# A change to a kernel

A Trainium2 kernel in Tile. Each change is traced through the code before it is run; then its result is given, and at the end why.

## The inputs

From the reference program:

~~~python
D_MODEL = 1024
BATCH = 1
SEQ = 512
DEPTH = 1
DEC_BATCH = 1
DEC_SEQ = 256
PAST_LEN = 128
HEAD_DIM = 64
N_HEADS_A = 8
N_HEADS_B = 4
N_HEADS_TOTAL = N_HEADS_A + N_HEADS_B
DILATED_BRANCHES = ((128, 1), (512, 4), (2048, 16))
A_WIDTH = N_HEADS_A * HEAD_DIM
B_QK_WIDTH = N_HEADS_B * 2 * HEAD_DIM
B_V_WIDTH = N_HEADS_B * 2 * HEAD_DIM
IN_WIDTH = 3 * A_WIDTH + 2 * B_QK_WIDTH + B_V_WIDTH
MIX_WIDTH = A_WIDTH + B_V_WIDTH
NUM_BUCKETS = 32
MAX_DISTANCE = 1024
Q_BLOCK = 128
N_KEYS = 128
N_EXPERTS = N_KEYS * N_KEYS
PEER_HEADS = 8
D_KEY = 256
D_KEY_HALF = D_KEY // 2
PEER_TOPK = 16
TOKEN_CHUNK = 128
NORM_EPS = 1e-6
NEG_INF = -1e30
ATTN_SCALE = HEAD_DIM ** -0.5
kernel_name = 'hymba_dilated_diff_peer_encoder'
_drawn_inputs = setup_inputs
def setup_inputs(seed: int = 0) -> dict:
    key = jax.random.key(seed)
    ks = jax.random.split(key, 20)
    f32 = jnp.float32
    def gain(k, shape):
        return 1.0 + 0.01 * jax.random.normal(k, shape, f32)
    return {
        'x_prompt': jax.random.normal(ks[0], (BATCH, SEQ, D_MODEL), f32),
        'x_sample': jax.random.normal(ks[1], (DEC_BATCH, DEC_SEQ, D_MODEL), f32),
        'rel_bias': 0.1 * jax.random.normal(ks[2], (NUM_BUCKETS, N_HEADS_TOTAL), f32),
        'attn_norm_g': gain(ks[3], (DEPTH, D_MODEL)),
        'w_in': jax.random.normal(ks[4], (DEPTH, D_MODEL, IN_WIDTH), f32) * D_MODEL ** -0.5,
        'q_norm_a': gain(ks[5], (DEPTH, HEAD_DIM)),
        'k_norm_a': gain(ks[6], (DEPTH, HEAD_DIM)),
        'q_norm_b': gain(ks[7], (DEPTH, HEAD_DIM)),
        'k_norm_b': gain(ks[8], (DEPTH, HEAD_DIM)),
        'lambda_q1': 0.1 * jax.random.normal(ks[9], (DEPTH, HEAD_DIM), f32),
        'lambda_k1': 0.1 * jax.random.normal(ks[10], (DEPTH, HEAD_DIM), f32),
        'lambda_q2': 0.1 * jax.random.normal(ks[11], (DEPTH, HEAD_DIM), f32),
        'lambda_k2': 0.1 * jax.random.normal(ks[12], (DEPTH, HEAD_DIM), f32),
        'diff_norm_g': gain(ks[13], (DEPTH, 2 * HEAD_DIM)),
        'w_out': jax.random.normal(ks[14], (DEPTH, MIX_WIDTH, D_MODEL), f32) * MIX_WIDTH ** -0.5,
        'ffn_norm_g': gain(ks[15], (DEPTH, D_MODEL)),
        'peer_w_q': jax.random.normal(ks[16], (DEPTH, D_MODEL, PEER_HEADS * D_KEY), f32) * D_MODEL ** -0.5,
        'peer_sub_keys': jax.random.normal(ks[17], (DEPTH, 2, N_KEYS, D_KEY_HALF), f32) * D_KEY_HALF ** -0.5,
        'peer_u': jax.random.normal(ks[18], (DEPTH, N_EXPERTS, D_MODEL), f32) * D_MODEL ** -0.5,
        'peer_v': jax.random.normal(ks[19], (DEPTH, N_EXPERTS, D_MODEL), f32) * D_MODEL ** -0.5,
    }
def setup_inputs(seed=0):
    import zlib
    import numpy as np
    out = dict(_drawn_inputs(seed))
    spreads = {}
    factors = {'attn_norm_g': 6.214,
     'q_norm_a': 8.0,
     'k_norm_a': 8.0,
     'q_norm_b': 8.0,
     'k_norm_b': 8.0,
     'lambda_q1': 7.3,
     'lambda_k1': 8.0,
     'diff_norm_g': 8.0,
     'ffn_norm_g': 8.0,
     'peer_w_q': 4.334,
     'peer_sub_keys': 4.288,
     'peer_u': 4.779,
     'peer_v': 4.278,
     'lambda_q2': 8.0,
     'lambda_k2': 8.0}
    for name, (base, spread) in spreads.items():
        noise = np.random.default_rng([zlib.crc32(name.encode()), seed]).standard_normal(out[name].shape)
        drawn = base * np.exp(spread * noise) if base else spread * noise
        out[name] = __import__('jax').numpy.asarray(drawn.astype(out[name].dtype))
    for name, factor in factors.items():
        out[name] = (out[name] * factor).astype(out[name].dtype)
    return out
~~~

## The kernel

This version passes the check below.

~~~python
import math
from contextlib import ExitStack
import numpy as np
import concourse.bass as bass
import concourse.tile as tile
from concourse import mybir
from concourse._compat import with_exitstack
F32 = mybir.dt.float32
F32R = mybir.dt.float32r
U32 = mybir.dt.uint32
AF = mybir.ActivationFunctionType
OP = mybir.AluOpType
AX = mybir.AxisListType
PSUM = bass.MemoryType.PSUM
DRAM = bass.MemoryType.DRAM
P = 128
D = 1024
DC = D // P
HD = 64
NHA = 8
NHB = 4
NH = NHA + NHB
TOPK = 16
PH = 8
NK = 128
NPK = PH * TOPK
EPS = 1e-6
SPAN = 512
NREL = 2 * SPAN
LAM0 = 0.8 - 0.6 * math.exp(-0.3 * 0)
SEQS = ((0, 4), (4, 2))
NT = 6
DENSE = 4
@with_exitstack
def tile_kernel(ctx, tc, xs_in, relb, onehot, logm, g1, w_in, gqk, lamv, gdiff, w_out, g2, g2row,
                w_q, skT, uT, uv, out_p, out_s, dbg=None):
    nc = tc.nc
    V, S, G, T = nc.vector, nc.scalar, nc.gpsimd, nc.tensor
    def f(ap):
        return ap.bitcast(F32)
    const = ctx.enter_context(tc.tile_pool(name="const", bufs=1))
    dram = ctx.enter_context(tc.tile_pool(name="dram", bufs=1, space=DRAM))
    def mm3(ps, ah, al, bh, bl, start, stop):
        T.matmul(ps, ah, bh, start=start, stop=False)
        T.matmul(ps, ah, bl, start=False, stop=False)
        T.matmul(ps, al, bh, start=False, stop=stop)
    ident = const.tile([P, P], F32, name="ident")
    G.memset(ident, 0.0)
    G.affine_select(out=ident, in_=ident, compare_op=OP.not_equal, fill=1.0, base=0,
                    pattern=[[-1, P]], channel_multiplier=1)
    iota_r = const.tile([P, P], F32, name="iota_r")
    G.iota(iota_r, pattern=[[1, P]], base=0, channel_multiplier=0, allow_small_or_imprecise_dtypes=True)
    mhalf = const.tile([P, 32], F32, name="mhalf")
    V.memset(mhalf, -0.5)
    g1c = const.tile([P, DC], F32, name="g1c")
    nc.sync.dma_start(g1c, g1)
    g2c = const.tile([P, DC], F32, name="g2c")
    nc.sync.dma_start(g2c, g2)
    gqk_c = const.tile([P, 4], F32, name="gqk_c")
    nc.sync.dma_start(gqk_c, gqk)
    gd_c = const.tile([P, 1], F32, name="gd_c")
    nc.sync.dma_start(gd_c, gdiff)
    V.tensor_scalar(gd_c, gd_c, 1.0 - LAM0, None, op0=OP.mult)
    gq_c = const.tile([P, 2], F32, name="gq_c")
    for m in range(2):
        V.tensor_scalar(gq_c[:, m:m + 1], gqk_c[:, 2 * m:2 * m + 1], HD ** -0.5, None, op0=OP.mult)
    lamc = const.tile([P, 1], F32, name="lamc")
    bias_d = dram.tile([NH, P, NREL], F32, name="bias_d")
    x1_d = [dram.tile([P, D], F32, name=f"x1_d{t}") for t in range(NT)]
    with tc.tile_pool(name="setup", bufs=1) as sp, tc.tile_pool(name="setup_ps", bufs=2, space=PSUM) as pp:
        lv = sp.tile([P, 4, HD], F32, name="lv")
        nc.sync.dma_start(lv, bass.AP(tensor=lamv.tensor, offset=lamv.offset, ap=[[0, P], [HD, 4], [1, HD]]))
        lsum = sp.tile([P, 2], F32, name="lsum")
        lscr = sp.tile([P, 2, HD], F32, name="lscr")
        V.tensor_tensor(lscr[:, 0], lv[:, 0], lv[:, 1], op=OP.mult)
        V.tensor_tensor(lscr[:, 1], lv[:, 2], lv[:, 3], op=OP.mult)
        V.tensor_reduce(lsum, lscr, axis=AX.X, op=OP.add)
        S.activation(lsum, lsum, AF.Exp)
        V.tensor_tensor(lamc, lsum[:, 0:1], lsum[:, 1:2], op=OP.subtract)
        V.tensor_scalar(lamc, lamc, LAM0, None, op0=OP.add)
        rb = sp.tile([32, NH], F32, name="rb")
        nc.sync.dma_start(rb, relb)
        oh = sp.tile([32, NREL], F32, name="oh")
        nc.sync.dma_start(oh, onehot)
        lm = sp.tile([NH, NREL], F32, name="lm")
        nc.sync.dma_start(lm, logm)
        bsum = sp.tile([NH, NREL], F32, name="bsum")
        for m in range(2):
            pb = pp.tile([P, 512], F32, name="pb")
            T.matmul(pb[:NH], rb, oh[:, m * 512:(m + 1) * 512], start=True, stop=True)
            V.tensor_tensor(bsum[:, m * 512:(m + 1) * 512], pb[:NH], lm[:, m * 512:(m + 1) * 512], op=OP.add)
        nc.sync.dma_start(bias_d, bsum[:, None, :].to_broadcast([NH, P, NREL]))
    front = ctx.enter_context(ExitStack())
    ps_mm = front.enter_context(tc.tile_pool(name="ps_mm", bufs=2, space=PSUM))
    ps_o = front.enter_context(tc.tile_pool(name="ps_o", bufs=2, space=PSUM))
    ps_tr = front.enter_context(tc.tile_pool(name="ps_tr", bufs=2, space=PSUM))
    ps_pl = front.enter_context(tc.tile_pool(name="ps_pl", bufs=2, space=PSUM))
    def split(hi, lo, raw, low=None):
        S.copy(hi, raw)
        (low or G).tensor_tensor(lo, raw, f(hi), op=OP.subtract)
    def norm_transpose(xt, gcol, dst_hi, dst_lo, c0, pool, xs_out=None):
        ss = pool.tile([P, 1], F32, name="ss")
        scr = pool.tile([P, D], F32, name="nscr")
        S.activation(scr, xt, AF.Square, accum_out=ss)
        ms = pool.tile([P, 1], F32, name="ms")
        V.tensor_scalar(ms, ss, 1.0 / D, EPS, op0=OP.mult, op1=OP.add)
        rs = pool.tile([P, 1], F32, name="rs")
        G.tensor_tensor(rs, ms, mhalf[:, :1], op=OP.pow)
        xs = xs_out if xs_out is not None else scr
        V.tensor_scalar(xs, xt, rs, None, op0=OP.mult)
        for h in range(2):
            pt = ps_tr.tile([P, 512], F32, name="pt")
            for k in range(4):
                T.transpose(pt[:, k * P:(k + 1) * P], xs[:, (4 * h + k) * P:(4 * h + k + 1) * P], ident)
            for k in range(4):
                d = 4 * h + k
                S.activation(dst_hi[:, d, c0:c0 + P], pt[:, k * P:(k + 1) * P], AF.Copy, scale=gcol[:, d:d + 1])
                V.scalar_tensor_tensor(dst_lo[:, d, c0:c0 + P], pt[:, k * P:(k + 1) * P], gcol[:, d:d + 1],
                                       f(dst_hi[:, d, c0:c0 + P]), op0=OP.mult, op1=OP.subtract)
    seq_of = [(0, t) for t in range(4)] + [(1, t) for t in range(2)]
    at = front.enter_context(ExitStack())
    projp = at.enter_context(tc.tile_pool(name="projp", bufs=1))
    proj = projp.tile([P, NT, 6, 512], F32, name="proj")
    hrs = projp.tile([P, NT, 4, 8], F32, name="hrs")
    xtp = front.enter_context(ExitStack())
    xtpool = xtp.enter_context(tc.tile_pool(name="xtp", bufs=1))
    xT = [[xtpool.tile([P, DC, n * P], F32R, name=f"xT{m}{i}") for i in range(2)]
          for m, (_, n) in enumerate(SEQS)]
    with tc.tile_pool(name="inp", bufs=2) as ip, tc.tile_pool(name="wst", bufs=1) as wp:
        for t in range(NT):
            xt = ip.tile([P, D], F32, name="xt")
            nc.sync.dma_start(xt, xs_in[t * P:(t + 1) * P, :])
            m, tt = seq_of[t]
            norm_transpose(xt, g1c, xT[m][0], xT[m][1], tt * P, ip)
        for nb in range(6):
            wh, wl = [], []
            for hf in range(2):
                raw = wp.tile([P, 4, 512], F32, name="wraw", bufs=2)
                nc.sync.dma_start(raw, w_in[hf * 512:(hf + 1) * 512, nb * 512:(nb + 1) * 512]
                                  .rearrange("(k p) n -> p k n", p=P))
                h_ = wp.tile([P, 4, 512], F32R, name="wh", bufs=3)
                l_ = wp.tile([P, 4, 512], F32R, name="wl", bufs=3)
                for k in range(4):
                    split(h_[:, k], l_[:, k], raw[:, k])
                wh.append(h_)
                wl.append(l_)
            for t in range(NT):
                m, tt = seq_of[t]
                cs = slice(tt * P, (tt + 1) * P)
                ps = ps_mm.tile([P, 512], F32, name="pmm")
                for d in range(DC):
                    mm3(ps, xT[m][0][:, d, cs], xT[m][1][:, d, cs], wh[d // 4][:, d % 4], wl[d // 4][:, d % 4],
                        d == 0, d == DC - 1)
                S.copy(proj[:, t, nb], ps)
                if nb in (2, 5):
                    continue
                qb = nb if nb < 2 else nb - 1
                sq = ip.tile([P, 8, HD], F32, name="sq")
                S.activation(sq.rearrange("p h d -> p (h d)"), ps, AF.Square)
                hs = ip.tile([P, 8], F32, name="hs")
                V.tensor_reduce(hs, sq, axis=AX.X, op=OP.add)
                V.tensor_scalar(hs, hs, 1.0 / HD, EPS, op0=OP.mult, op1=OP.add)
                G.tensor_tensor(hrs[:, t, qb], hs, mhalf[:, :8], op=OP.pow)
    xtp.close()
    mixs = ctx.enter_context(ExitStack())
    mixp = mixs.enter_context(tc.tile_pool(name="mixp", bufs=1, side="right"))
    mixT = [mixp.tile([P, DC, n * P], F32, name=f"mixT{m}") for m, (_, n) in enumerate(SEQS)]
    with tc.tile_pool(name="att", bufs=2) as ap_, tc.tile_pool(name="att1", bufs=1) as ap1:
        def qk_planes(t0, n, blk, col, gq, gk):
            qh = ap_.tile([P, 512], F32R, name="qh", bufs=4)
            kh = ap_.tile([P, 512], F32R, name="kh", bufs=4)
            kl = ap_.tile([P, 512], F32R, name="kl", bufs=4)
            w = n * P
            pq = ps_pl.tile([P, 512], F32, name="pl")
            pk = ps_pl.tile([P, 512], F32, name="pl")
            for pd, b, e in ((pq, blk, V), (pk, blk + 1, G)):
                qb = b if b < 2 else b - 1
                dup = ap_.tile([P, 4, 2, HD], F32, name=f"dup{b % 3}")
                e.tensor_tensor(dup[:, :n], proj[:, t0:t0 + n, b, None, col:col + HD].to_broadcast([P, n, 2, HD]),
                                hrs[:, t0:t0 + n, qb, col // HD, None, None].to_broadcast([P, n, 2, HD]), op=OP.mult)
                for i in range(n):
                    T.transpose(pd[:, i * P:(i + 1) * P], dup[:, i].rearrange("p a d -> p (a d)"), ident)
            S.activation(kh[:, :w], pk[:, :w], AF.Copy, scale=gk)
            V.scalar_tensor_tensor(kl[:, :w], pk[:, :w], gk, f(kh[:, :w]), op0=OP.mult, op1=OP.subtract)
            S.activation(qh[:, :w], pq[:, :w], AF.Copy, scale=gq)
            V.scalar_tensor_tensor(qh[HD:, :w], pq[HD:, :w], gq[HD:], f(qh[HD:, :w]), op0=OP.mult, op1=OP.subtract)
            return qh, kh, kl
        def probs(planes, q, n, toe):
            qh, kh, kl = planes
            w = n * P
            ps = ps_mm.tile([P, 512], F32, name="pmm")
            T.matmul(ps[:, :w], qh[:, q * P:(q + 1) * P], kh[:, :w], start=True, stop=False)
            T.matmul(ps[:, :w], qh[:, q * P:(q + 1) * P], kl[:, :w], start=False, stop=True)
            sc = ap_.tile([P, 512], F32, name="sc", bufs=4)
            mx = ap_.tile([P, 1], F32, name="mx", bufs=8)
            V.tensor_tensor_reduce(sc[:, :w], ps[:, :w], toe[:, 384 - P * q:384 - P * q + w], -1.0, 3.0e38,
                                   OP.add, OP.min, mx)
            pr = ap_.tile([P, 512], F32, name="pr", bufs=4)
            sm = ap_.tile([P, 1], F32, name="sm", bufs=8)
            S.activation(pr[:, :w], sc[:, :w], AF.Exp, bias=mx, scale=-1.0, accum_out=sm)
            rc = ap_.tile([P, 1], F32, name="rc", bufs=8)
            V.reciprocal(rc, sm)
            return pr, rc
        def transpose_probs(pr, q, n):
            pth = ap_.tile([P, 4, P], F32R, name="pth", bufs=4)
            ptl = ap_.tile([P, 4, P], F32R, name="ptl", bufs=4)
            pt = ps_tr.tile([P, 512], F32, name="pt")
            for k in range(n):
                T.transpose(pt[:, k * P:(k + 1) * P], pr[:, k * P:(k + 1) * P], ident)
            ptv = pt[:, :n * P].rearrange("p (k q) -> p k q", q=P)
            S.copy(pth[:, :n], ptv)
            V.tensor_tensor(ptl[:, :n], ptv, f(pth[:, :n]), op=OP.subtract)
            return pth, ptl
        def toeplitz(h):
            toe = ap_.tile([P, 896], F32, name="toe")
            nc.sync.dma_start(toe, bass.AP(tensor=bias_d.tensor, offset=bias_d.offset + h * P * NREL + 127,
                                           ap=[[NREL - 1, P], [1, 896]]))
            return toe
        for m, (t0, n) in enumerate(SEQS):
            w = n * P
            vh = ap1.tile([P, 4, 512], F32R, tag="vh", name="vah")
            vl = ap1.tile([P, 4, 512], F32R, tag="vl", name="val")
            for i in range(n):
                split(vh[:, i], vl[:, i], proj[:, t0 + i, 2])
            for pair in range(4):
                for hh in range(2):
                    h = 2 * pair + hh
                    po = ps_o.tile([P, 512], F32, name="pmm")
                    toe = toeplitz(h)
                    planes = qk_planes(t0, n, 0, h * HD, gq_c[:, 0:1], gqk_c[:, 1:2])
                    for q in range(n):
                        pr, rc = probs(planes, q, n, toe)
                        pn = ap_.tile([P, 512], F32, name="pn", bufs=4)
                        G.tensor_scalar(pn[:, :w], pr[:, :w], rc, 1.0, op0=OP.mult, op1=OP.mult)
                        pth, ptl = transpose_probs(pn, q, n)
                        vc = slice(pair * P, (pair + 1) * P)
                        for k in range(n):
                            mm3(po[:, q * P:(q + 1) * P], vh[:, k, vc], vl[:, k, vc], pth[:, k], ptl[:, k],
                                k == 0, k == n - 1)
                    hs = slice(hh * HD, (hh + 1) * HD)
                    S.copy(mixT[m][hs, pair, :w], po[hs, :w])
            bh = ap1.tile([P, 4, 512], F32R, tag="vh", name="vbh")
            bl = ap1.tile([P, 4, 512], F32R, tag="vl", name="vbl")
            for i in range(n):
                split(bh[:, i], bl[:, i], proj[:, t0 + i, 5])
            for h in range(NHB):
                toe = toeplitz(NHA + h)
                pl1 = qk_planes(t0, n, 3, (2 * h) * HD, gq_c[:, 1:2], gqk_c[:, 3:4])
                pl2 = qk_planes(t0, n, 3, (2 * h + 1) * HD, gq_c[:, 1:2], gqk_c[:, 3:4])
                po = ps_o.tile([P, 512], F32, name="pmm")
                for q in range(n):
                    p1, r1 = probs(pl1, q, n, toe)
                    p2, r2 = probs(pl2, q, n, toe)
                    pn = ap_.tile([P, 512], F32, name="pn", bufs=4)
                    G.tensor_scalar(pn[:, :w], p2[:, :w], r2, lamc, op0=OP.mult, op1=OP.mult)
                    V.scalar_tensor_tensor(pn[:, :w], p1[:, :w], r1, pn[:, :w], op0=OP.mult, op1=OP.subtract)
                    pth, ptl = transpose_probs(pn, q, n)
                    qs = slice(q * P, (q + 1) * P)
                    for k in range(n):
                        mm3(po[:, qs], pth[:, k], ptl[:, k], bh[:, k, h * P:(h + 1) * P],
                            bl[:, k, h * P:(h + 1) * P], k == 0, k == n - 1)
                pov = po[:, :w].rearrange("p (q d) -> p q d", d=P)
                sq = ap_.tile([P, 4, P], F32, name="osq")
                S.activation(sq[:, :n].rearrange("p q d -> p (q d)"), po[:, :w], AF.Square)
                hs = ap_.tile([P, 4], F32, name="ohs")
                V.tensor_reduce(hs[:, :n], sq[:, :n], axis=AX.X, op=OP.add)
                V.tensor_scalar(hs[:, :n], hs[:, :n], 1.0 / P, EPS, op0=OP.mult, op1=OP.add)
                hr = ap_.tile([P, 4], F32, name="ohr")
                G.tensor_tensor(hr[:, :n], hs[:, :n], mhalf[:, :n], op=OP.pow)
                on = ap_.tile([P, 4, P], F32, name="on")
                V.tensor_tensor(on[:, :n], pov, hr[:, :n, None].to_broadcast([P, n, P]), op=OP.mult)
                pt = ps_tr.tile([P, 512], F32, name="pt")
                for q in range(n):
                    T.transpose(pt[:, q * P:(q + 1) * P], on[:, q], ident)
                S.activation(mixT[m][:, 4 + h, :w], pt[:, :w], AF.Copy, scale=gd_c)
    at.close()
    late = ctx.enter_context(tc.tile_pool(name="late", bufs=1, side="left"))
    x2T = [[late.tile([P, DC, n * P], F32R, name=f"x2T{m}{i}") for i in range(2)] for m, (_, n) in enumerate(SEQS)]
    x2 = [late.tile([P, D], F32, name=f"x2_{t}") for t in range(NT)]
    if dbg is not None and "mix" in dbg:
        for m, (t0, n) in enumerate(SEQS):
            nc.sync.dma_start(dbg["mix"][:, :, t0 * P:(t0 + n) * P], mixT[m])
    with tc.tile_pool(name="outp", bufs=2) as op_, tc.tile_pool(name="wo", bufs=1) as wp:
        g2b = op_.tile([P, D], F32, name="g2b", bufs=1)
        nc.sync.dma_start(g2b, bass.AP(tensor=g2row.tensor, offset=g2row.offset, ap=[[0, P], [1, D]]))
        oh_ = wp.tile([P, DC, D], F32R, name="woh")
        ol_ = wp.tile([P, DC, D], F32R, name="wol")
        for d in range(DC):
            raw = op_.tile([P, D], F32, name="woraw")
            nc.sync.dma_start(raw, w_out[d * P:(d + 1) * P, :])
            split(oh_[:, d], ol_[:, d], raw)
        for t in range(NT):
            m, tt = seq_of[t]
            cs = slice(tt * P, (tt + 1) * P)
            xt = op_.tile([P, D], F32, name="xt2", bufs=1)
            nc.sync.dma_start(xt, xs_in[t * P:(t + 1) * P, :])
            x1 = op_.tile([P, D], F32, name="x1")
            mh = op_.tile([P, DC, P], F32R, name="mh", bufs=1)
            ml = op_.tile([P, DC, P], F32R, name="ml", bufs=1)
            split(mh, ml, mixT[m][:, :, cs])
            for h in range(2):
                hs = slice(h * 512, (h + 1) * 512)
                ps = ps_mm.tile([P, 512], F32, name="pmm")
                for d in range(DC):
                    mm3(ps, mh[:, d], ml[:, d], oh_[:, d, hs], ol_[:, d, hs],
                        d == 0, d == DC - 1)
                V.tensor_tensor(x1[:, hs], ps, xt[:, hs], op=OP.add)
            nc.sync.dma_start(x1_d[t], x1)
            norm_transpose(x1, g2c, x2T[m][0], x2T[m][1], tt * P, op_, xs_out=x2[t])
            G.tensor_tensor(x2[t], x2[t], g2b, op=OP.mult)
    if dbg is not None and "x1" in dbg:
        for t in range(NT):
            nc.sync.dma_start(dbg["x1"][t * P:(t + 1) * P], x1_d[t])
    mixs.close()
    eidx = [late.tile([P, NPK], U32, name=f"eidx{t}") for t in range(NT)]
    gate = [late.tile([P, NPK], F32, name=f"gate{t}") for t in range(NT)]
    with tc.tile_pool(name="rt1", bufs=1) as rp1:
      with tc.tile_pool(name="rt", bufs=2) as rp:
        sk = [rp1.tile([P, 2, P], F32R, name=f"sk{i}") for i in range(2)]
        skr = rp1.tile([P, 2, P], F32, name="skr")
        nc.sync.dma_start(skr, skT.rearrange("z k n -> k z n"))
        split(sk[0], sk[1], skr)
        tv = [rp1.tile([P, PH, 2, TOPK], F32, name=f"tv{t}") for t in range(NT)]
        ti = [rp1.tile([P, PH, 2, TOPK], U32, name=f"ti{t}") for t in range(NT)]
        for wb in range(8):
            raw = rp.tile([P, DC, 256], F32, name="wqraw")
            nc.sync.dma_start(raw, w_q[:, wb * 256:(wb + 1) * 256].rearrange("(k p) n -> p k n", p=P))
            qh_ = rp.tile([P, DC, 256], F32R, name="wqh")
            ql_ = rp.tile([P, DC, 256], F32R, name="wql")
            for d in range(0, DC, 2):
                split(qh_[:, d:d + 2], ql_[:, d:d + 2], raw[:, d:d + 2])
            for pz in (2 * wb, 2 * wb + 1):
                p_, z = divmod(pz, 2)
                ws = slice(z * P, (z + 1) * P)
                qT = {}
                for m, (t0, n) in enumerate(SEQS):
                    w = n * P
                    ps = ps_mm.tile([P, 512], F32, name="pmm")
                    for d in range(DC):
                        mm3(ps[:, :w], qh_[:, d, ws], ql_[:, d, ws], x2T[m][0][:, d], x2T[m][1][:, d],
                            d == 0, d == DC - 1)
                    hh = rp.tile([P, 512], F32R, name=f"qTh{m}")
                    ll = rp.tile([P, 512], F32R, name=f"qTl{m}")
                    S.copy(hh[:, :w], ps[:, :w])
                    V.tensor_tensor(ll[:, :w], ps[:, :w], f(hh[:, :w]), op=OP.subtract)
                    pt = ps_tr.tile([P, 512], F32, name="pt")
                    for i in range(n):
                        cs = slice(i * P, (i + 1) * P)
                        mm3(pt[:, cs], hh[:, cs], ll[:, cs], sk[0][:, z], sk[1][:, z], True, True)
                    sc = rp.tile([P, 4, NK], F32, name=f"sc{m}", bufs=4)
                    S.copy(sc[:, :n].rearrange("p t k -> p (t k)"), pt[:, :w])
                    for i in range(n):
                        t = t0 + i
                        a, b = tv[t][:, p_, z, 0:8], tv[t][:, p_, z, 8:16]
                        s2 = rp.tile([P, NK], F32, name="s2", bufs=3)
                        V.max(a, sc[:, i])
                        V.max_index(ti[t][:, p_, z, 0:8], a, sc[:, i])
                        V.match_replace(s2, a, sc[:, i], -3.0e38)
                        V.max(b, s2)
                        V.max_index(ti[t][:, p_, z, 8:16], b, s2)
      with tc.tile_pool(name="rt2", bufs=2) as rp:
        for t in range(NT):
            cand = rp.tile([P, PH, TOPK, TOPK], F32, name="cand")
            G.tensor_tensor(cand, tv[t][:, :, 0, :, None].to_broadcast([P, PH, TOPK, TOPK]),
                            tv[t][:, :, 1, None, :].to_broadcast([P, PH, TOPK, TOPK]), op=OP.add)
            best = rp.tile([P, PH, TOPK], F32, name="best")
            pos = rp.tile([P, PH, TOPK], U32, name="pos")
            for p_ in range(PH):
                cf = cand[:, p_].rearrange("p a b -> p (a b)")
                a, b = best[:, p_, 0:8], best[:, p_, 8:16]
                V.max(a, cf)
                V.max_index(pos[:, p_, 0:8], a, cf)
                c2 = rp.tile([P, 256], F32, name="c2", bufs=3)
                V.match_replace(c2, a, cf, -3.0e38)
                V.max(b, c2)
                V.max_index(pos[:, p_, 8:16], b, c2)
            g_ = gate[t].rearrange("p (a b) -> p a b", b=TOPK)
            V.tensor_tensor(g_, best, best[:, :, 0:1].to_broadcast([P, PH, TOPK]), op=OP.subtract)
            S.activation(gate[t], gate[t], AF.Exp)
            gs = rp.tile([P, PH], F32, name="gs")
            V.tensor_reduce(gs, g_, axis=AX.X, op=OP.add)
            gr = rp.tile([P, PH], F32, name="gr")
            V.reciprocal(gr, gs)
            V.tensor_tensor(g_, g_, gr[:, :, None].to_broadcast([P, PH, TOPK]), op=OP.mult)
            tif = rp.tile([P, PH, 2, TOPK], F32, name="tif")
            V.tensor_copy(tif, ti[t])
            kk = rp.tile([P, 2, PH, TOPK], U32, name="kk")
            V.tensor_scalar(kk[:, 0], pos, 4, None, op0=OP.logical_shift_right)
            V.tensor_scalar(kk[:, 1], pos, 15, None, op0=OP.bitwise_and)
            kf = rp.tile([P, 2, PH, TOPK], F32, name="kf")
            V.tensor_copy(kf, kk)
            ij = rp.tile([P, 2, PH, TOPK], F32, name="ij")
            for z in range(2):
                eq = rp.tile([P, PH, TOPK, TOPK], F32, name="eq")
                V.tensor_tensor(eq, kf[:, z, :, :, None].to_broadcast([P, PH, TOPK, TOPK]),
                                iota_r[:, None, None, :TOPK].to_broadcast([P, PH, TOPK, TOPK]), op=OP.is_equal)
                G.tensor_tensor(eq, eq, tif[:, :, z, None, :].to_broadcast([P, PH, TOPK, TOPK]), op=OP.mult)
                V.tensor_reduce(ij[:, z], eq, axis=AX.X, op=OP.add)
            ef = rp.tile([P, NPK], F32, name="ef")
            V.scalar_tensor_tensor(ef, ij[:, 0].rearrange("p a b -> p (a b)"), float(NK),
                                   ij[:, 1].rearrange("p a b -> p (a b)"), op0=OP.mult, op1=OP.add)
            V.tensor_copy(eidx[t], ef)
    if dbg is not None and "eidx" in dbg:
        for t in range(NT):
            nc.sync.dma_start(dbg["eidx"][t * P:(t + 1) * P], eidx[t])
            nc.sync.dma_start(dbg["gate"][t * P:(t + 1) * P], gate[t])
    front.close()
    with tc.tile_pool(name="ga", bufs=2) as gp:
        for t in range(NT):
            acc = gp.tile([P, D], F32, name="acc")
            nc.sync.dma_start(acc, x1_d[t])
            for b in range(0, NPK, 4):
                rows = []
                h = gp.tile([P, 4], F32, name="h", bufs=4)
                wgt = gp.tile([P, 4], F32, name="wgt", bufs=4)
                for k in range(4):
                    r = gp.tile([P, 2 * D], F32, name="row", bufs=9)
                    G.indirect_dma_start(out=r, out_offset=None, in_=uv,
                                         in_offset=bass.IndirectOffsetOnAxis(ap=eidx[t][:, b + k:b + k + 1], axis=0))
                    scr = gp.tile([P, D], F32, name="gscr")
                    V.tensor_tensor_reduce(scr, r[:, :D], x2[t], 1.0, 0.0, OP.mult, OP.add, h[:, k:k + 1])
                    rows.append(r)
                S.activation(wgt, h, AF.Gelu)
                V.tensor_tensor(wgt, wgt, gate[t][:, b:b + 4], op=OP.mult)
                for k in range(4):
                    V.scalar_tensor_tensor(acc, rows[k][:, D:], wgt[:, k:k + 1], acc, op0=OP.mult, op1=OP.add)
            dst = out_p[t * P:(t + 1) * P] if t < 4 else out_s[(t - 4) * P:(t - 3) * P]
            nc.sync.dma_start(dst, acc)
def _constants():
    rel = np.arange(NREL) - (SPAN - 1)
    n = np.abs(rel)
    nb, me = 16, 8
    large = me + (np.log(np.maximum(n, 1).astype(np.float32) / np.float32(me))
                  / np.float32(math.log(1024 / me)) * np.float32(nb - me)).astype(np.int32)
    large = np.minimum(large, nb - 1)
    bucket = (rel > 0).astype(np.int32) * nb + np.where(n < me, n, large)
    onehot = (bucket[None, :] == np.arange(32)[:, None]).astype(np.float32)
    mult = sum(((rel % d == 0) & (n <= w // 2)).astype(np.int32) for w, d in ((128, 1), (512, 4), (2048, 16)))
    row = np.where(mult > 0, np.log(np.maximum(mult, 1)), -1e30).astype(np.float32)
    logm = np.zeros((NH, NREL), np.float32)
    logm[:NHA] = row
    return onehot, logm
def _layout(inputs):
    a = {k: np.asarray(v) for k, v in inputs.items()}
    onehot, logm = _constants()
    c = np.ascontiguousarray
    return dict(
        xs_in=np.concatenate([a["x_prompt"].reshape(-1, D), a["x_sample"].reshape(-1, D)], 0),
        relb=c(a["rel_bias"]), onehot=onehot, logm=logm,
        g1=c(a["attn_norm_g"].reshape(DC, P).T),
        w_in=c(a["w_in"][0]),
        gqk=c(np.stack([np.concatenate([a[k][0], a[k][0]]) for k in ("q_norm_a", "k_norm_a", "q_norm_b", "k_norm_b")], 1)),
        lamv=c(np.concatenate([a[k] for k in ("lambda_q1", "lambda_k1", "lambda_q2", "lambda_k2")], 0)),
        gdiff=c(a["diff_norm_g"].reshape(P, 1)),
        w_out=c(a["w_out"][0]),
        g2=c(a["ffn_norm_g"].reshape(DC, P).T),
        g2row=c(a["ffn_norm_g"]),
        w_q=c(a["peer_w_q"][0]),
        skT=c(a["peer_sub_keys"][0].transpose(0, 2, 1)),
        uT=c(a["peer_u"][0].reshape(NK, NK, DC, P).transpose(1, 3, 2, 0)),
        uv=np.concatenate([a["peer_u"][0], a["peer_v"][0]], 1),
    )
def kernel(**inputs):
    import concourse.bacc as bacc
    from concourse.bass_utils import run_bass_kernel_spmd
    arrs = _layout(inputs)
    nc = bacc.Bacc("TRN2", target_bir_lowering=False, num_devices=1)
    arrays, args = {}, []
    for name, a in arrs.items():
        arrays[f"in_{name}_dram"] = a
        args.append(nc.dram_tensor(f"in_{name}_dram", a.shape, mybir.dt.from_np(a.dtype), kind="ExternalInput").ap())
    shapes = [(512, D), (256, D)]
    for i, s in enumerate(shapes):
        args.append(nc.dram_tensor(f"out_{i}_dram", s, F32, kind="ExternalOutput").ap())
    with tile.TileContext(nc) as tc:
        tile_kernel(tc, *args)
    r = run_bass_kernel_spmd(nc, [arrays], core_ids=[0])
    return (r.results[0]["out_0_dram"].reshape(1, 512, D), r.results[0]["out_1_dram"].reshape(1, 256, D))
~~~

## The check

Each version is built for the chip and then run in the instruction-level simulator with its race detector on. The run must end, and the outputs must be finite and agree with the reference within bounds. A version can fail by a data race, a semaphore race, a deadlock, NaN or inf, wrong values, a read of memory that it has not written, or a refusal by the build. The simulator fills memory that was never written with NaN and refuses most reads of bytes that still belong to an earlier tile. Tile gives a tile its slot at its first write; tiles of one tag take their slots in the order in which the code first writes them, while other ready work may be reordered; a deadlock over slots is found when the kernel is built.

## Change 1, to the kernel above

~~~diff
--- before.py
+++ after.py
@@ -275,8 +275,14 @@
                 S.activation(mixT[m][:, 4 + h, :w], pt[:, :w], AF.Copy, scale=gd_c)
     at.close()
     late = ctx.enter_context(tc.tile_pool(name="late", bufs=1, side="left"))
-    x2T = [[late.tile([P, DC, n * P], F32R, name=f"x2T{m}{i}") for i in range(2)] for m, (_, n) in enumerate(SEQS)]
-    x2 = [late.tile([P, D], F32, name=f"x2_{t}") for t in range(NT)]
+    x2p = [late.tile([P, DC, 512], F32R, name=f"x2p{i}") for i in range(2)]
+    x2r = {t: late.tile([P, D], F32, name=f"x2r{t}") for t in (4, 5)}
+    eidx = {t: late.tile([P, NPK], U32, name=f"eidx{t}") for t in (4, 5)}
+    gate = {t: late.tile([P, NPK], F32, name=f"gate{t}") for t in (4, 5)}
+    mid = ctx.enter_context(ExitStack())
+    midp = mid.enter_context(tc.tile_pool(name="midp", bufs=1, side="left"))
+    x2s = [midp.tile([P, DC, 256], F32R, name=f"x2s{i}") for i in range(2)]
+    x2T = [x2p, x2s]
     if dbg is not None and "mix" in dbg:
         for m, (t0, n) in enumerate(SEQS):
             nc.sync.dma_start(dbg["mix"][:, :, t0 * P:(t0 + n) * P], mixT[m])
@@ -306,126 +312,217 @@
                         d == 0, d == DC - 1)
                 V.tensor_tensor(x1[:, hs], ps, xt[:, hs], op=OP.add)
             nc.sync.dma_start(x1_d[t], x1)
-            norm_transpose(x1, g2c, x2T[m][0], x2T[m][1], tt * P, op_, xs_out=x2[t])
-            G.tensor_tensor(x2[t], x2[t], g2b, op=OP.mult)
+            norm_transpose(x1, g2c, x2T[m][0], x2T[m][1], tt * P, op_, xs_out=x2r.get(t))
+            if t in x2r:
+                G.tensor_tensor(x2r[t], x2r[t], g2b, op=OP.mult)
     if dbg is not None and "x1" in dbg:
         for t in range(NT):
             nc.sync.dma_start(dbg["x1"][t * P:(t + 1) * P], x1_d[t])
     mixs.close()
-    eidx = [late.tile([P, NPK], U32, name=f"eidx{t}") for t in range(NT)]
-    gate = [late.tile([P, NPK], F32, name=f"gate{t}") for t in range(NT)]
-    with tc.tile_pool(name="rt1", bufs=1) as rp1:
-      with tc.tile_pool(name="rt", bufs=2) as rp:
-        sk = [rp1.tile([P, 2, P], F32R, name=f"sk{i}") for i in range(2)]
-        skr = rp1.tile([P, 2, P], F32, name="skr")
-        nc.sync.dma_start(skr, skT.rearrange("z k n -> k z n"))
-        split(sk[0], sk[1], skr)
-        tv = [rp1.tile([P, PH, 2, TOPK], F32, name=f"tv{t}") for t in range(NT)]
-        ti = [rp1.tile([P, PH, 2, TOPK], U32, name=f"ti{t}") for t in range(NT)]
-        for wb in range(8):
-            raw = rp.tile([P, DC, 256], F32, name="wqraw")
-            nc.sync.dma_start(raw, w_q[:, wb * 256:(wb + 1) * 256].rearrange("(k p) n -> p k n", p=P))
-            qh_ = rp.tile([P, DC, 256], F32R, name="wqh")
-            ql_ = rp.tile([P, DC, 256], F32R, name="wql")
-            for d in range(0, DC, 2):
-                split(qh_[:, d:d + 2], ql_[:, d:d + 2], raw[:, d:d + 2])
-            for pz in (2 * wb, 2 * wb + 1):
-                p_, z = divmod(pz, 2)
-                ws = slice(z * P, (z + 1) * P)
-                qT = {}
-                for m, (t0, n) in enumerate(SEQS):
-                    w = n * P
-                    ps = ps_mm.tile([P, 512], F32, name="pmm")
-                    for d in range(DC):
-                        mm3(ps[:, :w], qh_[:, d, ws], ql_[:, d, ws], x2T[m][0][:, d], x2T[m][1][:, d],
-                            d == 0, d == DC - 1)
-                    hh = rp.tile([P, 512], F32R, name=f"qTh{m}")
-                    ll = rp.tile([P, 512], F32R, name=f"qTl{m}")
-                    S.copy(hh[:, :w], ps[:, :w])
-                    V.tensor_tensor(ll[:, :w], ps[:, :w], f(hh[:, :w]), op=OP.subtract)
-                    pt = ps_tr.tile([P, 512], F32, name="pt")
-                    for i in range(n):
-                        cs = slice(i * P, (i + 1) * P)
-                        mm3(pt[:, cs], hh[:, cs], ll[:, cs], sk[0][:, z], sk[1][:, z], True, True)
-                    sc = rp.tile([P, 4, NK], F32, name=f"sc{m}", bufs=4)
-                    S.copy(sc[:, :n].rearrange("p t k -> p (t k)"), pt[:, :w])
-                    for i in range(n):
-                        t = t0 + i
-                        a, b = tv[t][:, p_, z, 0:8], tv[t][:, p_, z, 8:16]
-                        s2 = rp.tile([P, NK], F32, name="s2", bufs=3)
-                        V.max(a, sc[:, i])
-                        V.max_index(ti[t][:, p_, z, 0:8], a, sc[:, i])
-                        V.match_replace(s2, a, sc[:, i], -3.0e38)
-                        V.max(b, s2)
-                        V.max_index(ti[t][:, p_, z, 8:16], b, s2)
-      with tc.tile_pool(name="rt2", bufs=2) as rp:
-        for t in range(NT):
-            cand = rp.tile([P, PH, TOPK, TOPK], F32, name="cand")
-            G.tensor_tensor(cand, tv[t][:, :, 0, :, None].to_broadcast([P, PH, TOPK, TOPK]),
-                            tv[t][:, :, 1, None, :].to_broadcast([P, PH, TOPK, TOPK]), op=OP.add)
-            best = rp.tile([P, PH, TOPK], F32, name="best")
-            pos = rp.tile([P, PH, TOPK], U32, name="pos")
-            for p_ in range(PH):
-                cf = cand[:, p_].rearrange("p a b -> p (a b)")
-                a, b = best[:, p_, 0:8], best[:, p_, 8:16]
-                V.max(a, cf)
-                V.max_index(pos[:, p_, 0:8], a, cf)
-                c2 = rp.tile([P, 256], F32, name="c2", bufs=3)
-                V.match_replace(c2, a, cf, -3.0e38)
-                V.max(b, c2)
-                V.max_index(pos[:, p_, 8:16], b, c2)
-            g_ = gate[t].rearrange("p (a b) -> p a b", b=TOPK)
-            V.tensor_tensor(g_, best, best[:, :, 0:1].to_broadcast([P, PH, TOPK]), op=OP.subtract)
-            S.activation(gate[t], gate[t], AF.Exp)
-            gs = rp.tile([P, PH], F32, name="gs")
-            V.tensor_reduce(gs, g_, axis=AX.X, op=OP.add)
-            gr = rp.tile([P, PH], F32, name="gr")
-            V.reciprocal(gr, gs)
-            V.tensor_tensor(g_, g_, gr[:, :, None].to_broadcast([P, PH, TOPK]), op=OP.mult)
-            tif = rp.tile([P, PH, 2, TOPK], F32, name="tif")
-            V.tensor_copy(tif, ti[t])
-            kk = rp.tile([P, 2, PH, TOPK], U32, name="kk")
-            V.tensor_scalar(kk[:, 0], pos, 4, None, op0=OP.logical_shift_right)
-            V.tensor_scalar(kk[:, 1], pos, 15, None, op0=OP.bitwise_and)
-            kf = rp.tile([P, 2, PH, TOPK], F32, name="kf")
-            V.tensor_copy(kf, kk)
-            ij = rp.tile([P, 2, PH, TOPK], F32, name="ij")
-            for z in range(2):
-                eq = rp.tile([P, PH, TOPK, TOPK], F32, name="eq")
-                V.tensor_tensor(eq, kf[:, z, :, :, None].to_broadcast([P, PH, TOPK, TOPK]),
-                                iota_r[:, None, None, :TOPK].to_broadcast([P, PH, TOPK, TOPK]), op=OP.is_equal)
-                G.tensor_tensor(eq, eq, tif[:, :, z, None, :].to_broadcast([P, PH, TOPK, TOPK]), op=OP.mult)
-                V.tensor_reduce(ij[:, z], eq, axis=AX.X, op=OP.add)
-            ef = rp.tile([P, NPK], F32, name="ef")
-            V.scalar_tensor_tensor(ef, ij[:, 0].rearrange("p a b -> p (a b)"), float(NK),
-                                   ij[:, 1].rearrange("p a b -> p (a b)"), op0=OP.mult, op1=OP.add)
+    sk = [midp.tile([P, 2, P], F32R, name=f"sk{i}") for i in range(2)]
+    skr = midp.tile([P, 2, P], F32, name="skr")
+    nc.sync.dma_start(skr, skT.rearrange("z k n -> k z n"))
+    split(sk[0], sk[1], skr)
+    tv = [midp.tile([P, PH, 2, TOPK], F32, name=f"tv{t}") for t in range(NT)]
+    ti = [midp.tile([P, PH, 2, TOPK], U32, name=f"ti{t}") for t in range(NT)]
+    rp = mid.enter_context(tc.tile_pool(name="rt", bufs=2))
+    rq = mid.enter_context(tc.tile_pool(name="rt2", bufs=1))
+    def route_keys(m):
+        t0, n = SEQS[m]
+        w = n * P
+        for pz in range(2 * PH):
+            p_, z = divmod(pz, 2)
+            raw = rp.tile([P, DC, P], F32, name="wqraw")
+            nc.sync.dma_start(raw, w_q[:, pz * P:(pz + 1) * P].rearrange("(k p) n -> p k n", p=P))
+            qh_ = rp.tile([P, DC, P], F32R, name="wqh")
+            ql_ = rp.tile([P, DC, P], F32R, name="wql")
+            split(qh_, ql_, raw)
+            ps = ps_mm.tile([P, 512], F32, name="pmm")
+            for d in range(DC):
+                mm3(ps[:, :w], qh_[:, d], ql_[:, d], x2T[m][0][:, d], x2T[m][1][:, d], d == 0, d == DC - 1)
+            hh = rp.tile([P, 512], F32R, name="qTh")
+            ll = rp.tile([P, 512], F32R, name="qTl")
+            S.copy(hh[:, :w], ps[:, :w])
+            V.tensor_tensor(ll[:, :w], ps[:, :w], f(hh[:, :w]), op=OP.subtract)
+            pt = ps_tr.tile([P, 512], F32, name="pt")
+            for i in range(n):
+                cs = slice(i * P, (i + 1) * P)
+                mm3(pt[:, cs], hh[:, cs], ll[:, cs], sk[0][:, z], sk[1][:, z], True, True)
+            sc = rp.tile([P, 4, NK], F32, name="rsc", bufs=4)
+            S.copy(sc[:, :n].rearrange("p t k -> p (t k)"), pt[:, :w])
+            for i in range(n):
+                t = t0 + i
+                a, b = tv[t][:, p_, z, 0:8], tv[t][:, p_, z, 8:16]
+                s2 = rp.tile([P, NK], F32, name="s2")
+                V.max(a, sc[:, i])
+                V.max_index(ti[t][:, p_, z, 0:8], a, sc[:, i])
+                V.match_replace(s2, a, sc[:, i], -3.0e38)
+                V.max(b, s2)
+                V.max_index(ti[t][:, p_, z, 8:16], b, s2)
+    def route_pairs(t, g_out):
+        cand = rq.tile([P, PH, TOPK, TOPK], F32, name="cand")
+        G.tensor_tensor(cand, tv[t][:, :, 0, :, None].to_broadcast([P, PH, TOPK, TOPK]),
+                        tv[t][:, :, 1, None, :].to_broadcast([P, PH, TOPK, TOPK]), op=OP.add)
+        best = rq.tile([P, PH, TOPK], F32, name="best", bufs=2)
+        pos = rq.tile([P, PH, TOPK], U32, name="pos", bufs=2)
+        for p_ in range(PH):
+            cf = cand[:, p_].rearrange("p a b -> p (a b)")
+            a, b = best[:, p_, 0:8], best[:, p_, 8:16]
+            V.max(a, cf)
+            V.max_index(pos[:, p_, 0:8], a, cf)
+            c2 = rq.tile([P, 256], F32, name="c2", bufs=2)
+            V.match_replace(c2, a, cf, -3.0e38)
+            V.max(b, c2)
+            V.max_index(pos[:, p_, 8:16], b, c2)
+        g_ = g_out.rearrange("p (a b) -> p a b", b=TOPK)
+        V.tensor_tensor(g_, best, best[:, :, 0:1].to_broadcast([P, PH, TOPK]), op=OP.subtract)
+        S.activation(g_out, g_out, AF.Exp)
+        gs = rq.tile([P, PH], F32, name="gs", bufs=2)
+        V.tensor_reduce(gs, g_, axis=AX.X, op=OP.add)
+        gr = rq.tile([P, PH], F32, name="gr", bufs=2)
+        V.reciprocal(gr, gs)
+        V.tensor_tensor(g_, g_, gr[:, :, None].to_broadcast([P, PH, TOPK]), op=OP.mult)
+        tif = rq.tile([P, PH, 2, TOPK], F32, name="tif", bufs=2)
+        V.tensor_copy(tif, ti[t])
+        kk = rq.tile([P, 2, PH, TOPK], U32, name="kk", bufs=2)
+        V.tensor_scalar(kk[:, 0], pos, 4, None, op0=OP.logical_shift_right)
+        V.tensor_scalar(kk[:, 1], pos, 15, None, op0=OP.bitwise_and)
+        kf = rq.tile([P, 2, PH, TOPK], F32, name="kf", bufs=2)
+        V.tensor_copy(kf, kk)
+        ij = rq.tile([P, 2, NPK], F32, name="ij", bufs=2)
+        for z in range(2):
+            eq = rq.tile([P, PH, TOPK, TOPK], F32, name="eq", bufs=2)
+            V.tensor_tensor(eq, kf[:, z, :, :, None].to_broadcast([P, PH, TOPK, TOPK]),
+                            iota_r[:, None, None, :TOPK].to_broadcast([P, PH, TOPK, TOPK]), op=OP.is_equal)
+            G.tensor_tensor(eq, eq, tif[:, :, z, None, :].to_broadcast([P, PH, TOPK, TOPK]), op=OP.mult)
+            V.tensor_reduce(ij[:, z].rearrange("p (a b) -> p a b", b=TOPK), eq, axis=AX.X, op=OP.add)
+        return ij
+    TB = 32
+    g_d = dram.tile([DENSE * P // TB, P, NK, TB], F32, name="g_d")
+    route_keys(0)
+    with tc.tile_pool(name="gm", bufs=2) as gm:
+        tsel = gm.tile([P, 3, 512], F32, name="tsel", bufs=1)
+        nsel = gm.tile([P, 512], F32, name="nsel", bufs=1)
+        for t in range(DENSE):
+            gt = gm.tile([P, NPK], F32, name="gt", bufs=1)
+            ij = route_pairs(t, gt)
+            pt = ps_tr.tile([P, 512], F32, name="pt")
+            for k, src in enumerate((ij[:, 0], ij[:, 1], gt)):
+                T.transpose(pt[:, k * P:(k + 1) * P], src, ident)
+            S.copy(tsel[:, :, t * P:(t + 1) * P], pt[:, :3 * P].rearrange("p (k c) -> p k c", c=P))
+            S.activation(nsel[:, t * P:(t + 1) * P], pt[:, :P], AF.Copy, scale=-1.0)
+            for tb in range(P // TB):
+                gb = gm.tile([P, NK, TB], F32, name="gb")
+                for c4 in range(TB // 4):
+                    c0 = t * P + tb * TB + c4 * 4
+                    oi = gm.tile([P, 4, P], F32, name="oi", bufs=3)
+                    oj = gm.tile([P, 4, P], F32, name="oj", bufs=3)
+                    on_act = c4 % 2 == 0
+                    if on_act:
+                        sq = gm.tile([P, 4, P], F32, name="isq", bufs=1)
+                        for c in range(4):
+                            S.activation(sq[:, c], iota_r, AF.Square, bias=nsel[:, c0 + c:c0 + c + 1])
+                        S.activation(oi, sq, AF.Relu, bias=1.0, scale=-1.0)
+                    for c in range(4):
+                        cc = c0 + c
+                        if not on_act:
+                            G.tensor_scalar(oi[:, c], iota_r, tsel[:, 0, cc:cc + 1], 1.0, op0=OP.is_equal, op1=OP.mult)
+                        V.tensor_scalar(oj[:, c], iota_r, tsel[:, 1, cc:cc + 1], tsel[:, 2, cc:cc + 1],
+                                        op0=OP.is_equal, op1=OP.mult)
+                    pg = ps_o.tile([P, 4, P], F32, tag="pmm", name="pg")
+                    for c in range(4):
+                        T.matmul(pg[:, c], oi[:, c], oj[:, c], start=True, stop=True)
+                    S.copy(gb[:, :, c4 * 4:c4 * 4 + 4].rearrange("p j t -> p t j"), pg)
+                nc.sync.dma_start(g_d[t * (P // TB) + tb], gb)
+        route_keys(1)
+        for t in (4, 5):
+            ij = route_pairs(t, gate[t])
+            ef = rq.tile([P, NPK], F32, name="ef", bufs=2)
+            V.scalar_tensor_tensor(ef, ij[:, 0], float(NK), ij[:, 1], op0=OP.mult, op1=OP.add)
             V.tensor_copy(eidx[t], ef)
-    if dbg is not None and "eidx" in dbg:
-        for t in range(NT):
-            nc.sync.dma_start(dbg["eidx"][t * P:(t + 1) * P], eidx[t])
-            nc.sync.dma_start(dbg["gate"][t * P:(t + 1) * P], gate[t])
+    mid.close()
     front.close()
-    with tc.tile_pool(name="ga", bufs=2) as gp:
-        for t in range(NT):
-            acc = gp.tile([P, D], F32, name="acc")
-            nc.sync.dma_start(acc, x1_d[t])
-            for b in range(0, NPK, 4):
-                rows = []
-                h = gp.tile([P, 4], F32, name="h", bufs=4)
-                wgt = gp.tile([P, 4], F32, name="wgt", bufs=4)
-                for k in range(4):
-                    r = gp.tile([P, 2 * D], F32, name="row", bufs=9)
-                    G.indirect_dma_start(out=r, out_offset=None, in_=uv,
-                                         in_offset=bass.IndirectOffsetOnAxis(ap=eidx[t][:, b + k:b + k + 1], axis=0))
-                    scr = gp.tile([P, D], F32, name="gscr")
-                    V.tensor_tensor_reduce(scr, r[:, :D], x2[t], 1.0, 0.0, OP.mult, OP.add, h[:, k:k + 1])
-                    rows.append(r)
-                S.activation(wgt, h, AF.Gelu)
-                V.tensor_tensor(wgt, wgt, gate[t][:, b:b + 4], op=OP.mult)
-                for k in range(4):
-                    V.scalar_tensor_tensor(acc, rows[k][:, D:], wgt[:, k:k + 1], acc, op0=OP.mult, op1=OP.add)
-            dst = out_p[t * P:(t + 1) * P] if t < 4 else out_s[(t - 4) * P:(t - 3) * P]
-            nc.sync.dma_start(dst, acc)
+    JB = 4
+    dp = ctx.enter_context(tc.tile_pool(name="dense", bufs=2))
+    gp = ctx.enter_context(tc.tile_pool(name="gath", bufs=2))
+    ps_u = ctx.enter_context(tc.tile_pool(name="ps_u", bufs=2, space=PSUM))
+    ps_b = ctx.enter_context(tc.tile_pool(name="ps_b", bufs=2, space=PSUM))
+    ps_y = ctx.enter_context(tc.tile_pool(name="ps_y", bufs=1, space=PSUM))
+    py = [ps_y.tile([P, 512], F32, name=f"py{d}") for d in range(4)]
+    yacc = dp.tile([P, 4, 512], F32, name="yacc", bufs=1)
+    vrows = uv.rearrange("(i j) d -> j i d", j=NK)
+    for jb in range(NK // JB):
+        gblk = dp.tile([P, DENSE * P // TB, JB, TB], F32, name="gblk")
+        nc.sync.dma_start(gblk, g_d[:, :, jb * JB:(jb + 1) * JB, :].rearrange("b i j t -> i b j t"))
+        pend = []
+        for jj in range(JB):
+            j = jb * JB + jj
+            ur = dp.tile([P, DC, P], F32, name="ur")
+            nc.sync.dma_start(ur, uT[j])
+            uh = dp.tile([P, DC, P], F32R, name="uh")
+            ul = dp.tile([P, DC, P], F32R, name="ul")
+            split(uh, ul, ur, G)
+            pu = ps_u.tile([P, 512], F32, name="pu")
+            for d in range(DC):
+                mm3(pu, uh[:, d], ul[:, d], x2p[0][:, d], x2p[1][:, d], d == 0, d == DC - 1)
+            ge = dp.tile([P, 512], F32, name="ge")
+            S.activation(ge, pu, AF.Gelu)
+            V.tensor_tensor(ge.rearrange("p (b t) -> p b t", t=TB), ge.rearrange("p (b t) -> p b t", t=TB),
+                            gblk[:, :, jj], op=OP.mult)
+            wh = dp.tile([P, 512], F32R, name="wh", bufs=5)
+            wl = dp.tile([P, 512], F32R, name="wl", bufs=5)
+            split(wh, wl, ge, V)
+            vr = dp.tile([P, D], F32, name="vr")
+            nc.sync.dma_start(vr, vrows[j, :, D:])
+            va = [dp.tile([P, 512], F32R, name=f"va{i}") for i in range(2)]
+            vb = [dp.tile([P, 512], F32R, name=f"vb{i}", bufs=6) for i in range(2)]
+            split(va[0], va[1], vr[:, :512], V)
+            split(vb[0], vb[1], vr[:, 512:], V)
+            for d in range(4):
+                ds_ = slice(d * P, (d + 1) * P)
+                mm3(py[d], va[0][:, ds_], va[1][:, ds_], wh, wl, j == 0, j == NK - 1)
+            pend.append((vb, wh, wl))
+        for d in range(4):
+            ds_ = slice(d * P, (d + 1) * P)
+            pb = ps_b.tile([P, 512], F32, name="pb")
+            for k, (vb, wh, wl) in enumerate(pend):
+                mm3(pb, vb[0][:, ds_], vb[1][:, ds_], wh, wl, k == 0, k == JB - 1)
+            if jb == 0:
+                V.tensor_copy(yacc[:, d], pb)
+            else:
+                V.tensor_tensor(yacc[:, d], pb, yacc[:, d], op=OP.add)
+    for t in (4, 5):
+        acc = gp.tile([P, D], F32, name="acc")
+        nc.sync.dma_start(acc, x1_d[t])
+        for b in range(0, NPK, 2):
+            rows = []
+            h = gp.tile([P, 2], F32, name="h", bufs=4)
+            wgt = gp.tile([P, 2], F32, name="wgt", bufs=4)
+            for k in range(2):
+                r = gp.tile([P, 2 * D], F32, name="row", bufs=4)
+                G.indirect_dma_start(out=r, out_offset=None, in_=uv,
+                                     in_offset=bass.IndirectOffsetOnAxis(ap=eidx[t][:, b + k:b + k + 1], axis=0))
+                scr = gp.tile([P, D], F32, name="gscr", bufs=1)
+                V.tensor_tensor_reduce(scr, r[:, :D], x2r[t], 1.0, 0.0, OP.mult, OP.add, h[:, k:k + 1])
+                rows.append(r)
+            S.activation(wgt, h, AF.Gelu)
+            V.tensor_tensor(wgt, wgt, gate[t][:, b:b + 2], op=OP.mult)
+            for k in range(2):
+                V.scalar_tensor_tensor(acc, rows[k][:, D:], wgt[:, k:k + 1], acc, op0=OP.mult, op1=OP.add)
+        nc.sync.dma_start(out_s[(t - 4) * P:(t - 3) * P], acc)
+    ysb = dp.tile([P, 4, 512], F32, tag="gblk", name="ysb")
+    for d in range(4):
+        S.copy(ysb[:, d], py[d])
+    yT = [ysb[:, d] for d in range(4)] + [yacc[:, d] for d in range(4)]
+    for t in range(DENSE):
+        x1 = gp.tile([P, D], F32, name="acc")
+        nc.sync.dma_start(x1, x1_d[t])
+        for h in range(2):
+            pt = ps_u.tile([P, 512], F32, name="pu")
+            for k in range(4):
+                T.transpose(pt[:, k * P:(k + 1) * P], yT[4 * h + k][:, t * P:(t + 1) * P], ident)
+            V.tensor_tensor(x1[:, h * 512:(h + 1) * 512], pt, x1[:, h * 512:(h + 1) * 512], op=OP.add)
+        nc.sync.dma_start(out_p[t * P:(t + 1) * P], x1)
 def _constants():
     rel = np.arange(NREL) - (SPAN - 1)
     n = np.abs(rel)
@@ -472,7 +569,7 @@
     shapes = [(512, D), (256, D)]
     for i, s in enumerate(shapes):
         args.append(nc.dram_tensor(f"out_{i}_dram", s, F32, kind="ExternalOutput").ap())
-    with tile.TileContext(nc) as tc:
+    with tile.TileContext(nc, schedule_with_timeline_sim=True) as tc:
         tile_kernel(tc, *args)
     r = run_bass_kernel_spmd(nc, [arrays], core_ids=[0])
     return (r.results[0]["out_0_dram"].reshape(1, 512, D), r.results[0]["out_1_dram"].reshape(1, 256, D))
~~~

### Trace

1. Inventory of the diff, in order.
 - `late` now holds `x2p0/1`, `x2r4/5`, and `eidx` and `gate` for t=4,5. `midp` holds `x2s0/1`, and `x2T = [x2p, x2s]`.
 - The output loop passes `x2r.get(t)`, and the g2b multiply runs only for t=4,5.
 - `sk`, `skr`, `tv`, `ti` move to `midp`. Pools `rt` and `rt2` hold the work of `route_keys(m)` and `route_pairs(t, g_out)`.
 - Pool `gm` builds gate blocks with one-hot matmuls (`pg`, tag `pmm` of `ps_o`) and stores them to DRAM `g_d`.
 - The dense loop is new: pools `dense`, `gath`, `ps_u`, `ps_b`, `ps_y`. It runs 32 blocks of 4 j values.
 - The gather is kept for t=4,5, two rows at a time. A final transpose and add covers t=0..3.
 - `TileContext` gains `schedule_with_timeline_sim=True`.

2. For t=0..3, `xs_out` is None. Does `xs` then hold stale bytes? `xs = xs_out if xs_out is not None else scr`, and `V.tensor_scalar(xs, xt, rs, ...)` writes all 1024 columns before the transposes. The Square result in `scr` is not needed again. For t=4,5 the multiply by g2b still follows the transposes. `x2p` is written for tt=0..3 (columns 0..511) and `x2s` for tt=0,1 (0..255), so both are filled.

3. Space in the output phase: const about 1.3 KiB, late 42, midp 31, mixT 24, outp about 40.2, wo 64, giving about 202.5 KiB. The limit in the Trainium skill's SBUF page is 224 − 16 = 208 KiB per partition.

4. Space with `gm` open, in bytes.
 - const: 512+512+128+6·32 = 1344.
 - late: 32768+8192+1024+1024 = 43008.
 - midp: 16384+2048+1024+6144+6144 = 31744.
 - rt: wqraw, wqh, wql 24576; qTh, qTl 8192; rsc 8192; s2 1024: 41984.
 - rt2: cand 8192, best 1024, pos 1024, c2 2048, gs and gr 128, tif, kk, kf, ij 8192, eq 16384, ef 1024: 38016.
 - gm: tsel 6144, nsel 2048, gt 512, gb 32768, oi 6144, oj 6144, isq 2048: 55808.
 - Total 211904 against about 212,800: about 900 bytes remain. The passing input phase already reaches 1344+74496+49152+20736+65536 = 211264, so a total of this size is plausible.

5. Dense phase: const and late 44352. `dense` is gblk 16384, ur, uh, ul 24576, ge 4096, wh and wl 20480, vr 8192, va 8192, vb 24576, yacc 8192 = 114688. `gath` is acc 8192, h and wgt 256, row 32768, gscr 4096 = 45312. Total 204352. This fits.

6. PSUM: `front.close()` frees 8 banks. Then 2 `pu` + 2 `pb` + 4 `py` = 8. Each `[P, 512]` fp32 tile is one bank.

7. Pool order: `mid` is above `late` on the left; `outp` and `wo` are closed and `mixs.close()` has run before `rt` opens. `gm` closes before `mid.close()`. The nesting is proper.

8. `route_keys`: pz=0 loads w_q columns 0..127 and pz=15 loads 1920..2047, the same columns as `wb*256 + z*128`. For m=1, w=256: only `:w` of `qTh` and `:n` of `rsc` are written, and only those are read. `tv[t]` and `ti[t]` are complete after pz=15. `route_pairs` for 0..3 comes after `route_keys(0)`, and for 4,5 after `route_keys(1)`.

9. One-hot build. `tsel[:, 0]` on partition s is slot s's i for each token, `tsel[:, 1]` its j, `tsel[:, 2]` its gate. The odd path gives `oi = (iota == i)`. The even path gives Square(iota − i), then Relu(1 − sq): 1 at equality, and 0 at distance 1 or more. Integers up to 16129 are exact in fp32. `oj` is gate·(iota == j). `T.matmul(pg[:, c], oi, oj)` gives [i, j] = the summed gate over 128 slots, so an expert chosen by two heads gets both gates, which is correct because Gelu(h) is shared.

10. Four `start=True` matmuls share one `pg` bank. Is an earlier result lost? The Trainium skill's PSUM page says the flag clears bits over the bank and not data. Each group is a single matmul, so nothing accumulates afterwards.

11. `g_d`: for t=0, tb=0 the index is 0; t=3, tb=3 gives 15; the shape has 512/32 = 16. `gb` is [i, j, 32] and `g_d[b]` matches. The load for jb=31 takes j 124..127, giving [128, 16, 4, 32], which is gblk's shape. Token b·32+t equals column t·128+tb·32+..., consistent with `x2p`. Every plane is stored before any load in code order, and `g_d` is a Tile DRAM tile, so the loads wait on the stores.

12. Dense operands. `uT` is `transpose(1, 3, 2, 0)` = [j, part, chunk, i], so `uT[j]` fits `ur`, and `pu` is [i, token]. `vrows[j, :, D:]` picks rows i·128+j and the peer_v half. `va` or `vb` as stationary with `wh` or `wl` moving gives [d, token], summed over i and then j.

13. Accumulation: `py[d]` starts at j=0 and stops at j=127. Do interleaved `pu` and `pb` groups clear its bits? Each `py` tile has its own bank, and every other start lands in a different one. `pb` starts at k=0 and stops at k=3. `yacc` is copied at jb=0, then added 31 times.

14. Slots: `pend` holds 4 sets of `wh`/`wl` (5 slots) and `vb` (6). j=4 takes the fifth `wh`. j=5 needs the slot of j=0, whose last readers are the `pb` matmuls of jb=0. Those need only j=0..3 and the `yacc` evacuation of `pb` (2 slots), never j=5. No cycle appears. `va` with 2 slots is consumed within its own j.

15. Gather: 2 rows per step from 4 slots, each released after its `acc` update. `h[:, 0:1]` and `h[:, 1:2]` are both written before Gelu. `acc` has 2 slots: t=4, t=5, then the four x1 tiles, each freed by its store.

16. `ysb` with `tag="gblk"` is 8192 bytes, equal to gblk, and its four slices are written before the transposes. `yT[4h+k]` maps chunks 0..3 to `py` and 4..7 to `yacc`, in d order. x1_d is added once.

17. Engine rules: GpSimd touches only SBUF (`oi`, `ul`, `eq`, `cand`). The PSUM reads of `pg`, `pu`, `pb`, `py` are by ScalarE or VectorE, each with at most one PSUM input. PSUM writes come from TensorE alone. F32R operands are all written by S.copy or a VectorE or GpSimd subtract into F32R tiles; `oi`/`oj` are a matched fp32 pair.

18. Open points: the immediate `bias=1.0` on Relu, and how the builder treats `schedule_with_timeline_sim=True`. The deciding code is not printed, and no printed line speaks against either.

19. Precision: the score and value sums use hi/lo splits with three products, the scheme the routing already relies on. The expert choice is computed as before.

20. Weighing: no fault was followed to a failure. The riskiest new access is the strided read of `g_d`, closed by the index match in step 11 and by the tile-tracked stores. The tightest SBUF limit is the margin of about 900 bytes in step 4. A pass is forecast, with leftover risk in space and in the new scheduling option.

Verdict before the run: it passes the check (chance of passing: 80 in 100).

### Result

The version passed the check.

## Why change 1 passed

A near version deadlocked:

~~~text
DeadlockException: Deadlock detected!
Tile acc_22333 (needed by I-22334, InstDMACopy from kernel.py::520) is waiting for a slot of tag 'acc' (without tag= or offset=, a tile's tag is its name) of pool 'gath' (bufs=2); all of that tag's slots are held by acc_22303, acc_22318.
Tile ge_22299 (needed by I-22300, InstTensorCopy from kernel.py::515) is waiting for a slot of tag 'ge' (without tag= or offset=, a tile's tag is its name) of pool 'dense' (bufs=2); all of that tag's slots are held by ge_22295, ge_22297.
[cut]
~~~

From that version to this one:

~~~diff
--- before.py
+++ after.py
@@ -511,9 +511,8 @@
                 V.scalar_tensor_tensor(acc, rows[k][:, D:], wgt[:, k:k + 1], acc, op0=OP.mult, op1=OP.add)
         nc.sync.dma_start(out_s[(t - 4) * P:(t - 3) * P], acc)
+    ysb = dp.tile([P, 4, 512], F32, tag="gblk", name="ysb")
     for d in range(4):
-        ysb = dp.tile([P, 512], F32, name="ge")
-        S.copy(ysb, py[d])
-        py[d] = ysb
-    yT = [py[d] for d in range(4)] + [yacc[:, d] for d in range(4)]
+        S.copy(ysb[:, d], py[d])
+    yT = [ysb[:, d] for d in range(4)] + [yacc[:, d] for d in range(4)]
     for t in range(DENSE):
         x1 = gp.tile([P, D], F32, name="acc")
~~~

The easiest place to break is the tail that drains `py`. Every `yT` plane is read for every `t` in `range(DENSE)`, so the four copies of `py` must all be live together until the last token block. Here they are slices of one tile, `ysb = dp.tile([P, 4, 512], F32, tag="gblk", name="ysb")`. It needs one of the two `gblk` slots, and the earlier `gblk` tiles have their last reads in the dense loop's `V.tensor_tensor`, none of which waits on the tail. Its size equals `gblk`: 4·512·4 = 16·4·32·4 = 8192 bytes.

The near version took four separate tiles named `ge`, a tag with 2 slots. The message shows `ge_22299` waiting while `ge_22295` and `ge_22297` hold both. Those two are read by the transposes of all four `t`, and even the first block's h=0 group needs all four planes. So neither can be released before the third is written. The `acc` line is likely the consequence: two x1 tiles hold the `acc` slots waiting for those transposes, and the third waits for a slot.

The rule is the stated one of slots at first write in code order, confirmed by the message: tiles live at once under one tag cannot outnumber `bufs`.

On a chip. No chip run of this version is shown, and a pass in the simulator leaves that open.

The trace in hindsight. The forecast was right. Step 16 came nearest: it sized `ysb` and placed its writes before the transposes, but did not count how many drained planes live at once against the tag's slots. Step 14 made that kind of count for `wh` and `vb`, and step 15 for `row` and `acc`; both hold. Step 20 named the `g_d` read as the riskiest access and so passed over the tail.

Step 17 is false in "all written by S.copy or a VectorE or GpSimd subtract": `x2p[0]` and `x2s[0]` are written by `S.activation(..., AF.Copy, scale=gcol[:, d:d + 1])`.

The byte totals recount as given, 211904 and 204352. Step 18 left `bias=1.0` and `schedule_with_timeline_sim=True` open on unprinted builder code; the pass settles both for this check.

To carry over. When accumulators are drained into SBUF tiles under a reused tag, count the tiles live together until their last reader against that tag's `bufs`. Matching size and write-before-read order do not show that the slots suffice.
